# A change to a kernel

A Trainium2 kernel in Tile. Each change is traced through the code before it is run; then its result is given, and at the end why.

## The inputs

From the reference program:

~~~python
D_MODEL = 1024
BATCH = 1
SEQ = 512
DEPTH = 1
PLE_DIM = 256
NORM_EPS = 1e-6
DA_HEADS = 4
DA_HEAD_DIM = 64
DA_V_DIM = 2 * DA_HEAD_DIM
DA_QK = DA_HEADS * 2 * DA_HEAD_DIM
DA_WIDTH = DA_HEADS * DA_V_DIM
DA_IN_WIDTH = 2 * DA_QK + DA_WIDTH
ROPE_THETA = 500000.0
ROT_DIM = DA_HEAD_DIM // 4
Q_BLOCK = 128
RW_HEAD = 64
RW_WIDTH = D_MODEL - DA_WIDTH
RW_HEADS = RW_WIDTH // RW_HEAD
DECAY_LORA = 64
AAA_LORA = 64
GATE_LORA = 128
RW_IN_WIDTH = 3 * RW_WIDTH + DECAY_LORA + AAA_LORA + GATE_LORA
RW_GN_EPS = 64e-5
IN_WIDTH = DA_IN_WIDTH + RW_IN_WIDTH
PEER_HEADS = 8
N_KEYS = 128
N_EXPERTS = N_KEYS * N_KEYS
PEER_TOPK = 16
PEER_QDIM = 256
PEER_HALF = PEER_QDIM // 2
TOKEN_BLOCK = 128
kernel_name = "hymba_diffattn_rwkv7_peer_block"
~~~

The reference program's inputs, by name, type and shape:

~~~text
x: float32 [1, 512, 1024]
p: float32 [1, 1, 512, 256]
positions: int32 [1, 512]
norm_mix_g: float32 [1, 1024]
w_in: float32 [1, 1024, 3328]
lam_q1: float32 [1, 64]
lam_k1: float32 [1, 64]
lam_q2: float32 [1, 64]
lam_k2: float32 [1, 64]
da_subln_g: float32 [1, 128]
rw_mu: float32 [1, 1792]
rw_w0: float32 [1, 512]
rw_w_up: float32 [1, 64, 512]
rw_a0: float32 [1, 512]
rw_a_up: float32 [1, 64, 512]
rw_g_up: float32 [1, 128, 512]
rw_k_k: float32 [1, 512]
rw_k_a: float32 [1, 512]
rw_r_k: float32 [1, 8, 64]
rw_ln_g: float32 [1, 512]
rw_ln_b: float32 [1, 512]
w_out: float32 [1, 1024, 1024]
norm_ffn_g: float32 [1, 1024]
peer_w_q: float32 [1, 1024, 2048]
peer_sub_keys: float32 [1, 8, 2, 128, 128]
peer_u: float32 [1, 16384, 1024]
peer_v: float32 [1, 16384, 1024]
norm_ple_g: float32 [1, 1024]
ple_gate_w: float32 [1, 1024, 1024]
ple_proj_w: float32 [1, 256, 1024]
norm_final_g: float32 [1024]
~~~

## The kernel

This version passes the check below. Parts that the changes do not touch are left out, as marked.

~~~python
import math
from contextlib import ExitStack
import numpy as np
import concourse.bass as bass
import concourse.tile as tile
from concourse import mybir
F32 = mybir.dt.float32
F32R = mybir.dt.float32r
F16 = mybir.dt.float16
I32 = mybir.dt.int32
U32 = mybir.dt.uint32
AF = mybir.ActivationFunctionType
OP = mybir.AluOpType
AX = mybir.AxisListType
PSUM = bass.MemoryType.PSUM
T = 512
D = 1024
NB = 4
KC = 8
RW0 = 1536
LORA0 = 3072
NEG = -3.0e38
EPS = 1e-6
# ... lines 24 to 33 stand in the diff
class Kernel:
    def __init__(self, tc, a, dbg=None):
        self.tc, self.nc, self.a = tc, tc.nc, a
        self.dbg = dbg or {}
        self.flip = 0
    def debug(self, name, src, dst=None):
        if name in self.dbg:
            self.nc.sync.dma_start(self.a[name] if dst is None else dst, src)
# ... lines 42 to 50 left out
    def pool(self, ctx, name, bufs=1, **kw):
        if kw.get("space") != bass.MemoryType.DRAM:
            kw["reuse_waits"] = "tile"
        return ctx.enter_context(self.tc.tile_pool(name=name, bufs=bufs, **kw))
    def load_bcast(self, pool, name, n, **kw):
        t = pool.tile([128, n], F32, name="b_" + name, **kw)
        self.nc.sync.dma_start(t, bcast_row(self.a[name], n))
        return t
    def rsqrt(self, pool, x, cols, name):
        nc = self.nc
        half = pool.tile([128, cols], F32, name=name + "h")
# ... lines 62 to 67 left out
        for _ in range(3):
# ... lines 69 to 76 left out
    def behind(self, i, first):
        self.tc.add_manual_dep(i.ins, first.ins.name, mybir.DependencyInfo(
# ... lines 79 to 85 left out
    def split_later(self, hi, lo, src, eng=None, g=None):
        nc = self.nc
        eng = eng or nc.vector
# ... lines 89 to 98 left out
    def split(self, *args, **kw):
        self.split_later(*args, **kw)()
    def transpose_split(self, psum, xn, hi, lo, t0=0, k_to=0, tag="tp"):
        nc = self.nc
        nk = xn.shape[1] // 128
        for k0 in range(0, nk, 4):
            kn = min(4, nk - k0)
            ps = psum.tile([128, 4, 128], F32, name="tps", tag=tag)
            for k in range(kn):
                nc.tensor.transpose(ps[:, k, :], xn[:, (k0 + k) * 128:(k0 + k + 1) * 128], self.ident)
            d = slice(k_to + k0, k_to + k0 + kn)
            self.split(hi[:, d, t0:t0 + 128], lo[:, d, t0:t0 + 128], ps[:, :kn, :])
    def fetch(self, src, pattern=None):
        raw = self.wp.tile([128, D], F32, name="wraw", tag="raw", bufs=3)
        n = 1
        for x in src.shape[1:]:
            n *= x
        self.nc.sync.dma_start(raw[:, :n] if len(src.shape) == 2 else
                               raw[:, :n].rearrange("p (k n) -> p k n", k=src.shape[1]), src)
        return raw[:, :n]
    def halves_of(self, n):
        whi = self.wp.tile([128, D], F32R, name="whi", tag="hi", bufs=2)
        wlo = self.wp.tile([128, D], F32R, name="wlo", tag="lo", bufs=2)
        return whi[:, :n], wlo[:, :n]
    def halves(self, raw, eng=None):
        whi, wlo = self.halves_of(raw.shape[1])
        self.split(whi, wlo, raw, eng)
        return whi, wlo
    def stream(self, w, c0, n, nk=KC, eng=None, g=None):
        for k in range(0, nk, 2):
            raw = self.fetch(w[k * 128:(k + 2) * 128, c0:c0 + n].rearrange("(k p) n -> p k n", k=2))
            if g is None:
                hi, lo = self.halves(raw, eng)
            else:
                hi, lo = self.halves_of(raw.shape[1])
            for j in range(2):
                s = slice(j * n, (j + 1) * n)
# ... lines 136 to 142 stand in the diff
            if midway and k == nk // 2:
                midway()
            for b in range(NB):
                s = slice(b * 128, b * 128 + 128)
                o = accs[b][:, :n]
# ... lines 148 to 155 stand in the diff
            raw = self.fetch(w[k * 128:(k + 1) * 128, :])
            if k < 2:
                hi, lo = self.halves_of(raw.shape[1])
            else:
                hi = pool.tile([128, D], F32R, name=f"rhi{k}")
                lo = pool.tile([128, D], F32R, name=f"rlo{k}")
            self.split(hi, lo, raw, eng[k % len(eng)] if eng else None, None if g is None else g[:, k:k + 1])
            out.append((hi, lo))
        return out
    def proj_block(self, psum, hi, lo, w, consume, bufs=4):
        for e in range(2):
            self.proj_parts(psum, [(hi, lo, e)], w, [lambda ps: consume(e, ps)], bufs)
    def proj_parts(self, psum, parts, w, consumers, bufs=4):
        nc = self.nc
        outs = [psum.tile([128, 512], F32, name="accr", tag="acc", bufs=bufs) for _ in parts]
        for k, (whi, wlo) in enumerate(w):
            for o, (hi, lo, e) in zip(outs, parts):
                d = slice(512 * e, 512 * e + 512)
                hk, lk = (x[k // 4][:, k % 4] if isinstance(x, list) else x[:, k] for x in (hi, lo))
                nc.tensor.matmul(o, hk, whi[:, d], start=(k == 0), stop=False)
                nc.tensor.matmul(o, hk, wlo[:, d], start=False, stop=False)
                nc.tensor.matmul(o, lk, whi[:, d], start=False, stop=(k == len(w) - 1))
        for o, consume in zip(outs, consumers):
            consume(o)
# ... lines 180 to 247 left out
    def rope_tables(self, pool, tmp):
# ... lines 249 to 262 left out
        def f(name):
            return tmp.tile([128, n], F32, name=name)
        def parts(v, bits, k=3):
# ... lines 266 to 291 left out
        for step, nme in ((2.0 ** 20, "h2"), (2.0 ** 9, "h1")):
            h = high(x0, step, nme)
            c = parts(math.remainder(step, 2 * math.pi), 12)
            y = f(nme + "y")
            nc.vector.tensor_scalar(y, h, c[0] / step, None, op0=OP.mult)
            reduce(y, nme)
            for cc in c[1:]:
                nc.vector.scalar_tensor_tensor(y, h, cc / step, y, op0=OP.mult, op1=OP.add)
# ... lines 300 to 309 left out
        w = f("xw")
        nc.vector.tensor_scalar(x0, x0, math.pi / 2, None, op0=OP.add)
        nc.vector.tensor_scalar(w, x0, math.pi, -2 * math.pi, op0=OP.is_gt, op1=OP.mult)
        nc.vector.tensor_add(x0, x0, w)
# ... lines 314 to 322 stand in the diff
        zt = {}
        mu = self.p2("mu")
        nc.sync.dma_start(mu[:, :n], bcast_row(self.a["rw_mu"][:, g0:g0 + n], n))
        def consume(b, ps):
            z = self.p2("z")
            zt[b] = z
            nc.scalar.activation(z[:, :n], ps, AF.Copy, scale=rs[:, b:b + 1])
            zp = self.p2("zp")
# ... lines 331 to 338 left out
            nc.gpsimd.tensor_tensor(o, z[:, :n], zp[:, :n], op=OP.add)
            zs[b] = o
        return zs, consume
    def rw_keys(self, k):
        nc, sm, p2 = self.nc, self.small, self.p2
        kk = p2("kk")
        self.behind(nc.vector.tensor_mul(kk, k, self.k_k), self.last_lo)
        sq = p2("ksq")
        self.behind(nc.scalar.activation(sq, kk, AF.Square), self.last_hi)
        nr = sm.tile([128, 8], F32, name="knr")
        nc.vector.tensor_reduce(nr, sq.rearrange("p (h i) -> p h i", h=8), axis=AX.X, op=OP.add)
        nr = self.rsqrt(sm, nr, 8, "knx")
        nc.vector.tensor_scalar(nr, nr, 1e12, None, op0=OP.min)
        kk3 = kk.rearrange("p (h i) -> p h i", h=8)
        nc.vector.tensor_tensor(kk3, kk3, nr[:, :, None].to_broadcast([128, 8, 64]), op=OP.mult)
        return kk
    def rw_prepare(self, b, psum, r, k, v, kk, lx, st):
        nc = self.nc
        ident, sm, p2, p4 = self.ident, self.small, self.p2, self.p4
        st["v"] = v
        nc.scalar.activation(lx[:, 0:64], lx[:, 0:64], AF.Tanh)
        nc.scalar.activation(lx[:, 128:256], lx[:, 128:256], AF.Sigmoid)
        pt = psum.tile([128, 3, 128], F32, name="ptl", tag="tp")
        nc.tensor.transpose(pt[0:64, 0, :], lx[:, 0:64], ident)
        nc.tensor.transpose(pt[0:64, 1, :], lx[:, 64:128], ident)
        nc.tensor.transpose(pt[:, 2, :], lx[:, 128:256], ident)
# ... lines 365 to 367 left out
        st["lg"] = sm.tile([128, 128], F32, name="lg", bufs=NB)
        nc.vector.tensor_copy(st["lg"], pt[:, 2, :])
        p1 = psum.tile([128, 512], F32, name="plw", tag="mm")
        nc.tensor.matmul(p1, lw[:, 0, :], self.w_up, start=True, stop=True)
        sw = p2("sw")
        nc.scalar.activation(sw, p1, AF.Sigmoid)
        pa = psum.tile([128, 512], F32, name="pla", tag="mm")
        nc.tensor.matmul(pa, lw[:, 1, :], self.a_up, start=True, stop=True)
        aa = p2("aa")
        nc.scalar.activation(aa, pa, AF.Sigmoid)
        pc = psum.tile([128, 512], F32, name="pcum", tag="mm")
        nc.tensor.matmul(pc, self.tri_le, sw, start=True, stop=True)
        e_in, e_inv, e_ex, e_end = p2("e_in"), p2("e_inv"), p2("e_ex"), p2("e_end")
        nc.vector.scalar_tensor_tensor(e_ex, sw, EXPH, pc, op0=OP.mult, op1=OP.add)
# ... lines 382 to 384 left out
        pr = psum.tile([128, 512], F32, name="prem", tag="mm")
        nc.tensor.matmul(pr, self.tri_gt, sw, start=True, stop=True)
        nc.scalar.activation(e_end, pr, AF.Exp)
        pp = psum.tile([128, 4, 4], F32, name="ppc", tag="tp")
        for m in range(4):
            nc.tensor.matmul(pp[:, m, :], sw[:, m * 128:(m + 1) * 128], self.chunk_ind, start=True, stop=True)
        st["pc"] = sm.tile([128, 4, 4], F32, name="pcc", bufs=NB)
        nc.scalar.activation(st["pc"], pp, AF.Exp)
        yield
        ka = p2("ka")
        nc.vector.scalar_tensor_tensor(ka, aa, 1.0, self.k_a, op0=OP.subtract, op1=OP.mult)
        k2 = k
        nc.vector.scalar_tensor_tensor(k2, ka, 1.0, k, op0=OP.add, op1=OP.mult)
        bon = p2("bon")
        nc.gpsimd.tensor_tensor(bon, r, k2, op=OP.mult)
        nc.gpsimd.tensor_tensor(bon, bon, self.r_k, op=OP.mult)
        st["bonus"] = sm.tile([128, 8], F32, name="bonus", bufs=NB)
        nc.vector.tensor_reduce(st["bonus"], bon.rearrange("p (h i) -> p h i", h=8), axis=AX.X, op=OP.add)
# ... lines 403 to 405 left out
        nc.vector.tensor_mul(rt, r, e_in)
        nc.vector.tensor_mul(aa, aa, kk)
        yield
        bh, kh = p2("bh"), p2("kh")
        nc.gpsimd.tensor_tensor(bh, aa, e_end, op=OP.mult)
        nc.gpsimd.tensor_tensor(kh, k2, e_end, op=OP.mult)
        nc.sync.dma_start(self.d_bh[b], bh)
        nc.sync.dma_start(self.d_kh[b], kh)
        be, kt = aa, k2
        nc.vector.tensor_mul(be, aa, e_inv)
        nc.vector.tensor_mul(kt, k2, e_inv)
        yield
        art = p4("art", [128, 4, 2, 128])
        bet, ktt = p2("beT"), p2("ktT")
        st["rtT"] = p2("rtT", [128, 4, 128])
        for src, dst in ((be, bet), (al, art[:, :, 0, :]), (rt, art[:, :, 1, :]), (kt, ktt)):
# ... lines 422 to 424 left out
            if dst is bet or dst is ktt:
                nc.scalar.activation(dst, pt.rearrange("p m t -> p (m t)"), AF.Copy)
            else:
                nc.scalar.activation(dst, pt, AF.Copy)
                if src is rt:
                    nc.vector.tensor_copy(st["rtT"], pt)
        yield
        aab, aak, ark = (p4(x, [128, 8, 128]) for x in ("aab", "aak", "ark"))
        st["arb"] = p4("arb", [128, 8, 128])
        for lhs, d0, d1 in ((bet, aab, st["arb"]), (ktt, aak, ark)):
            for m2 in range(2):
                for s in range(2):
# ... lines 437 to 442 left out
                    h = slice(4 * m2 + s, 4 * m2 + s + 3, 2)
                    nc.vector.tensor_tensor(d0[:, h, :], ps[:, :, 0, :],
                                            self.mask2[:, None, 0, :].to_broadcast([128, 2, 128]), op=OP.mult)
                    nc.vector.tensor_tensor(d1[:, h, :], ps[:, :, 1, :],
                                            self.mask2[:, None, 1, :].to_broadcast([128, 2, 128]), op=OP.mult)
            yield
            if lhs is bet:
                for c in range(4):
                    q = slice(32 * c, 32 * c + 32)
                    ad = self.ad[b // 2]
                    dst = bass.AP(tensor=ad.tensor, offset=ad.offset + (b % 2 * 32 + c * 8) * 1024,
                                  ap=[[32, 32], [1024, 8], [1, 32]])
                    nc.sync.dma_start(dst, aab[q, :, 32 * c:32 * c + 32])
        for x, dram in ((aak, self.d_xg[b][:, 512:1024]), (ark, self.d_yk[b])):
            pg = psum.tile([128, 8, 64], F32, name="pg", tag="mm")
            for h in range(8):
                nc.tensor.matmul(pg[:, h, :], x[:, h, :], v[:, h * 64:h * 64 + 64], start=True, stop=True)
            g = p2("akv")
            nc.scalar.activation(g, pg.rearrange("p h v -> p (h v)"), AF.Copy)
            nc.sync.dma_start(dram, g)
# ... lines 463 to 482 stand in the diff
        nc.gpsimd.memset(tt, 0.0)
        for c in range(4):
            q = slice(32 * c, 32 * c + 32)
            td = self.td[b // 2]
            src = bass.AP(tensor=td.tensor, offset=td.offset + (b % 2 * 32 + c * 8) * 1024,
                          ap=[[32, 32], [1024, 8], [1, 32]])
# ... lines 489 to 498 stand in the diff
            for h in range(4):
                d = slice((4 * q + h) * 64, (4 * q + h) * 64 + 64)
# ... lines 501 to 506 stand in the diff
            pm = psum.tile([128, 4, 64], F32, name="pmt", tag="mm")
            for h in range(8):
                m, o = h // 2, 64 * (h % 2)
                nc.tensor.matmul(pm[o:o + 64, m, :], wu[q, 0, h, :], st["bh"][q, h * 64:h * 64 + 64],
                                 start=True, stop=True)
            nc.scalar.activation(mt[:, c, :, :], pm, AF.Copy)
        st["mt"] = mt
        pr = psum.tile([128, 4, 128], F32, name="prp", tag="mm")
        for h in range(8):
            m, o = h // 2, 64 * (h % 2)
            nc.tensor.matmul(pr[o:o + 64, m, :], wu[:, 0, h, :], st["arb"][:, h, :], start=True, stop=True)
        nc.vector.tensor_tensor(st["rtT"], pr, st["rtT"], op=OP.add)
        st["rp"] = st["rtT"]
    def rw_states(self, b, st, s_in, psum):
        nc = self.nc
        st["s"] = []
        s = s_in
        for c in range(4):
# ... lines 525 to 542 stand in the diff
            else:
                for h in range(8):
                    m, o = h // 2, 64 * (h % 2)
                    nc.tensor.matmul(ps[o:o + 64, m, :], st["mt"][o:o + 64, c, m, :], s[o:o + 64, m, :],
                                     start=False, stop=(m == 3), skip_group_check=True)
                nc.vector.tensor_tensor(new, s, st["pc"][:, :, c, None].to_broadcast([128, 4, 64]), op=OP.mult)
                nc.vector.tensor_tensor(new, ps, new, op=OP.add)
            s = new
            yield
        st["after"] = s
    def rw_out(self, b, st, psum, out):
        nc = self.nc
        sm = self.small
        p3 = psum.tile([128, 512], F32, name="plg", tag="mm")
        nc.tensor.matmul(p3, st["lg"], self.g_up, start=True, stop=True)
        g = self.p2("rwg")
        nc.scalar.activation(g, p3, AF.Copy)
        bv = self.p2("bv", [128, 8, 64])
        nc.gpsimd.tensor_tensor(bv, st["v"].rearrange("p (h v) -> p h v", h=8),
                                st["bonus"][:, :, None].to_broadcast([128, 8, 64]), op=OP.mult)
# ... lines 563 to 565 left out
        yk = st["yk"].rearrange("p (h v) -> p h v", h=8)
        for par in range(2):
            py = psum.tile([128, 4, 64], F32, name="py", tag="mm")
# ... lines 569 to 582 left out
        nc.vector.tensor_reduce(mean, y, axis=AX.X, op=OP.add)
# ... lines 584 to 588 left out
        nc.vector.tensor_reduce(var, sq, axis=AX.X, op=OP.add)
# ... lines 590 to 616 left out
    def da_block(self, b, qT, kT, vs, psum, out):
        nc = self.nc
        nk = (b + 1) * 128
        sm = self.small
        av = []
        for h in range(4):
# ... lines 623 to 636 left out
            nc.vector.scalar_tensor_tensor(p[0][:, :nk], p[1][:, :nk], st[:, 3:4], p[0][:, :nk], op0=OP.mult,
                                           op1=OP.add)
# ... lines 639 to 641 left out
            if h % 2 == 0:
                ah2 = self.p4("ah", [128, 2, 4, 128])
            ah = ah2[:, h % 2]
            nc.scalar.activation(ah[:, :b + 1, :], pt[:, :b + 1, :], AF.Copy)
            av.append(ah)
            yield
        po = psum.tile([128, 4, 128], F32, name="po", tag="acc", bufs=4)
# ... lines 649 to 653 left out
        sq = self.p2("osq", [128, 4, 128])
        nc.scalar.activation(sq, po, AF.Square)
        nc.vector.tensor_reduce(ss, sq, axis=AX.X, op=OP.add)
        r = self.rstd(sm, ss, 128, EPS, cols=4, name="ors")
# ... lines 658 to 663 stand in the diff
        with ExitStack() as ctx:
            dram = self.pool(ctx, "mx_dram", space=bass.MemoryType.DRAM)
            self.ad = [dram.tile([64, 1024], F32, name=f"ad{i}") for i in range(2)]
            self.td = [dram.tile([64, 1024], F32, name=f"td{i}") for i in range(2)]
            self.d_xg = [dram.tile([128, 1024], F32, name=f"d_xg{b}") for b in range(NB)]
            self.d_bh, self.d_kh, self.d_yk = ([dram.tile([128, 512], F32, name=f"d_{x}{b}") for b in range(NB)]
                                               for x in ("bh", "kh", "yk"))
            cpool = self.pool(ctx, "mx_const")
            self.small = self.pool(ctx, "mx_small", 2)
            c1 = ExitStack()
            act = self.pool(c1, "mx_act", side="right")
            hi = act.tile([128, KC, T], F32R, name="uhi")
            lo = act.tile([128, KC, T], F32R, name="ulo")
            g = cpool.tile([128, KC], F32, name="g_mix")
            nc.sync.dma_start(g, a["norm_mix_gT"])
            rs = cpool.tile([128, NB], F32, name="r_mix")
            self.pages = self.pool(ctx, "mx_pages")
            xs = []
            for b in range(NB):
                xs.append(self.p4("x"))
                nc.sync.dma_start(xs[b], a["x"][b * 128:b * 128 + 128, :])
                self.transpose_split(psum, xs[b], hi, lo, b * 128, tag="mm")
            def row_scales():
                for b in range(NB):
                    ssb = self.small.tile([128, 1], F32, name="ss")
                    self.squares(self.p4("sqs"), xs[b], ssb)
                    self.rms(rs[:, b:b + 1], ssb)
            self.mixer_consts(cpool)
            p2, p4 = self.p2, self.p4
            zs = {}
            for tag, c0, n in (("k", 512, 512), ("l", 1536, 256), ("r", 0, 512), ("v", 1024, 512)):
                z, consume = self.shift_group(rs, (lambda: self.small.tile([128, 256], F32, name="zsl", bufs=NB))
                                              if tag == "l" else (lambda: p2("zs")), c0, n)
                self.proj(psum, hi, lo, w, RW0 + c0, n, consume, g=g, midway=None if zs else row_scales)
                zs[tag] = z
                if tag == "r":
                    kks = [self.rw_keys(zs["k"][b]) for b in range(NB)]
            self.rope_tables(cpool, cpool)
            self.lambdas(cpool)
            qT, kT, vs = {}, [p4(f"kT{i}", [128, 2, T]) for i in range(2)], {}
            def eat_q(b, ps):
                z = p2("z")
                nc.scalar.activation(z, ps, AF.Copy, scale=rs[:, b:b + 1])
                qT[b] = p2("qT", [128, 4, 128])
                self.da_prepare(b, z, qT[b], psum)
            def eat_k(b, ps):
                z = p2("z")
                nc.scalar.activation(z, ps, AF.Copy, scale=rs[:, b:b + 1])
                self.da_prepare(b, z, kT, psum)
            def eat_v(b, ps):
                vs[b] = p2("dav")
# ... lines 715 to 729 stand in the diff
            post = self.pool(ctx, "mx_post", side="right")
            self.late_consts(cpool)
            def rw():
                s = None
                for b in range(NB):
                    self.rw_solved(b, sts[b], post, psum)
                    yield
                    yield from self.rw_states(b, sts[b], s, psum)
                    s = sts[b]["after"]
                    self.rw_out(b, sts[b], psum, ocat[b][:, 512:1024])
                    yield
            def da():
                for b in range(NB):
# ... lines 743 to 760 stand in the diff
        with ExitStack() as ctx:
            act = self.pool(ctx, "op_act")
            w = self.resident(act, a["w_out"], range(2), (nc.vector, nc.gpsimd))
            for b in range(NB):
                nc.sync.dma_start(h[b], a["x"][b * 128:b * 128 + 128, :])
            for b in range(NB):
                hi, lo = first if b == 0 else (act.tile([128, KC, 128], F32R, name=f"o{x}{b}") for x in ("hi", "lo"))
                self.transpose_split(psum, ocat[b][:, 0:512], hi, lo, tag="mm")
                self.transpose_split(psum, ocat[b][:, 512:1024], hi, lo, k_to=4, tag="mm")
                if b == 0:
                    w += self.resident(act, a["w_out"], range(2, KC), (nc.vector, nc.gpsimd))
                def eat(e, ps):
                    d = slice(512 * e, 512 * e + 512)
                    nc.vector.tensor_tensor(h[b][:, d], ps, h[b][:, d], op=OP.add)
                    scr = act.tile([128, 512], F32, name="sqo", bufs=2)
                    nc.scalar.activation(scr, h[b][:, d], AF.Square, accum_out=ss[:, b, e:e + 1])
                self.proj_block(psum, hi, lo, w, eat)
    def top16(self, tmp, src, n, vals, idx):
        nc = self.nc
        nc.vector.max(vals[:, 0:8], src)
        nc.vector.max_index(idx[:, 0:8], vals[:, 0:8], src)
        rest = tmp.tile([128, n], F32, name=f"rest{n}", bufs=2)
        nc.vector.match_replace(rest, vals[:, 0:8], src, NEG)
        nc.vector.max(vals[:, 8:16], rest)
        nc.vector.max_index(idx[:, 8:16], vals[:, 8:16], rest)
    def retrieve(self, hi, lo, pool):
# ... lines 787 to 789 left out
        runs, n = [], 0
# ... lines 791 to 795 left out
        with ExitStack() as ctx:
            qp = self.pool(ctx, "q_t", 2)
            tmp = self.pool(ctx, "q_tmp", 2)
            sc = self.pool(ctx, "q_sc", 2, space=PSUM)
            keys = qp.tile([128, 16, 128], F32, name="keys", bufs=1)
# ... lines 801 to 807 left out
                    accs = [psum.tile([128, 512], F32, name=f"accq{j}", tag="acc") for j in range(4)]
# ... lines 809 to 845 left out
        for i, ni, nj, at in runs:
# ... lines 847 to 867 left out
    def peer(self, outer, acc0, hdram, rp, hi, lo, xn0, u2, close):
        tc, nc, a = self.tc, self.nc, self.a
        NT = T - 128
        GS = 2.0 ** 14
        GRP, TB, AHEAD, ROWS = 64, 8, 42, 4
# ... lines 873 to 875 left out
        PAGE = PR * NT
        NQ = NT // TB
        flat = "p h k -> p (h k)"
        with ExitStack() as ctx:
            dram = self.pool(ctx, "pe_dram", space=bass.MemoryType.DRAM)
            wp = self.wp
            cst, slots, cp, gp = [None] * 4
            outs, weights, cs = {}, {}, {}
            ahead = [dram.tile([128, NT], F32, name=f"ahead{n}") for n in range(AHEAD)]
            def fetch(tick):
                kind, c = tick
                src = a["ple_gate_w"][c * 128:(c + 1) * 128, :] if kind == "T" else a["peer_uT"][c].rearrange("p k j -> p (k j)") if kind == "H" else \
                    a["peer_v"][c * 128:c * 128 + 128, :]
                weights[tick] = self.fetch(src)
            def halves(tick):
                kind, c = tick
                raw = weights[tick]
                weights[tick] = self.halves_of(raw.shape[1])
                if kind == "T":
                    return self.split_later(*weights[tick], raw, nc.vector, g_ple[:, c:c + 1])
                return self.split_later(*weights[tick], raw,
                                        nc.gpsimd if kind == "H" or c < AHEAD - 1 else nc.vector)
# ... lines 898 to 908 left out
                    g = rp.tile([128, D], F32, name="row", bufs=ROWS)[:, :NT]
# ... lines 910 to 943 left out
            first = gates[:, PAGE:].rearrange("p (i t) -> p i t", i=GRP)
# ... lines 945 to 961 left out
                it = rp.tile([128, D], F32, name="row", bufs=ROWS)[:, :NT].bitcast(I32)
# ... lines 963 to 1004 left out
            def combine(c, psum, among=()):
                vhi, vlo = weights.pop(("V", c))
                chi, clo = cs.pop(c)
                for b in range(NB - 1):
                    s = slice(b * 128, b * 128 + 128)
                    if c == 0:
                        for e in range(2):
                            outs[b, e] = psum.tile([128, 512], F32, name=f"po{b}{e}", tag=f"po{b}{e}")
# ... lines 1013 to 1033 left out
                    row = rp.tile([128, D], F32, name="row", bufs=ROWS)
# ... lines 1035 to 1064 left out
            with tc.manual_schedule():
# ... lines 1066 to 1075 left out
                for i in range(AHEAD, len(ticks)):
# ... lines 1077 to 1079 left out
                        r = rp.tile([128, D], F32, name="row", bufs=ROWS)
# ... lines 1081 to 1091 left out
                    else:
# ... lines 1093 to 1106 left out
                                use()
                            first_half(0, "hid")
                            first_half(1, "g")
                        combine(n, ph, ready)
# ... lines 1111 to 1132 stand in the diff
            inner.enter_context(tc.manual_schedule())
            act = self.pool(ctx, "t_act")
            tmp = self.pool(ctx, "t_tmp", 2)
            gate = a["ple_gate_w"]
            w = {0: begun[0]}
            raws = dict(enumerate(begun))
            for k in range(3, KC):
                raws[k] = act.tile([128, D], F32, name=f"graw{k}")
                nc.sync.dma_start(raws[k], gate[k * 128:(k + 1) * 128, :])
# ... lines 1142 to 1148 stand in the diff
            ss = [act.tile([128, 4], F32, name=f"ssf{b}") for b in range(NB)]
            accs = {}
            banks = iter([f"po{b}{e}" for b in (0, 1, 2, 0, 1) for e in range(2)])
            def weight(k, eng=None):
                w[k] = [act.tile([128, D], F32R, name=f"g{x}{k}") for x in ("hi", "lo")]
                self.split(*w[k], raws[k], eng, g=g[:, k:k + 1])
            def add(b):
                for e in range(2):
                    d = slice(512 * e, 512 * e + 512)
                    nc.vector.tensor_tensor(h[b][:, d], outs[b - 1, e], h[b][:, d], op=OP.add)
            def squares(b):
                ssb = tmp.tile([128, 1], F32, name="ss")
                nc.scalar.activation(tmp.tile([128, D], F32, name="sqs", bufs=1), h[b], AF.Square, accum_out=ssb)
                self.rms(rs[:, b:b + 1], ssb)
            def part(b, c0, n, ks, order):
                for k in ks:
                    if k == order[0]:
                        accs[b, c0] = psum.tile([128, 512], F32, name="accr", tag=next(banks))[:, :n]
                    o, d = accs[b, c0], slice(c0, c0 + n)
                    hk, lk = (x[k // 4][:, k % 4] if isinstance(x, list) else x[:, k] for x in hs[b])
# ... lines 1169 to 1171 left out
            def eat(b, c0, n, i):
                d = slice(c0, c0 + n)
                sg = tmp.tile([128, 512], F32, name="psg")[:, :n]
                last = nc.scalar.activation(sg, accs.pop((b, c0)), AF.Sigmoid, scale=rs[:, b:b + 1])
                if (b, c0 + n) == (NB - 1, D):
                    self.behind(nc.scalar.activation(tmp.tile([128, 1], F32, name="early"), self.eps, AF.Sqrt), last)
                nc.vector.tensor_mul(sg, sg, pp[b][:, d])
                nc.vector.tensor_add(h[b][:, d], h[b][:, d], sg)
                nc.scalar.activation(sg, h[b][:, d], AF.Square, accum_out=ss[b][:, i:i + 1])
# ... lines 1181 to 1201 left out
            for b in range(1, NB):
# ... lines 1203 to 1208 left out
                for k in (2 * b + 2, 2 * b + 3):
                    if k < KC:
                        weight(k, nc.gpsimd if k == KC - 1 else nc.vector)
            for k in (6, 7):
                for c0 in (0, 512):
                    part(0, c0, 512, (k,), order)
# ... lines 1215 to 1217 left out
            for i, c0 in enumerate((0, 512)):
                eat(0, c0, 512, i)
            finish(0, 2)
            for b in range(1, NB):
                cuts = ((0, 512), (512, 512)) if b < NB - 1 else ((0, 512), (512, 256), (768, 256))
                for i, (c0, n) in enumerate(cuts):
                    part(b, c0, n, order, order)
                    eat(b, c0, n, i)
                finish(b, len(cuts))
    def build(self):
        nc, a = self.nc, self.a
# ... lines 1229 to 1234 stand in the diff
                def tile(s, *args, **kw):
                    s.pool = s.pool or self.pool(octx, "ocat", side="right")
                    return s.pool.tile(*args, **kw)
            late = Late()
            mctx = ExitStack()
            mpsum = self.pool(mctx, "mx_psum", 2, space=PSUM)
            ocat = self.mixers(late, mpsum)
            hp = self.pool(ctx, "h")
            h = [hp.tile([128, D], F32, name="h0")]
# ... lines 1244 to 1246 left out
            h += [hx.tile([128, D], F32, name=f"h{b}") for b in range(1, NB)]
            ictx = ExitStack()
            inp = self.pool(ictx, "n2_in", 2)
            g = self.load_bcast(inp, "norm_ffn_g", D, bufs=1)
# ... lines 1251 to 1258 stand in the diff
                dhi = sp.tile([128, KC, T - 128], F32R, name="u2dhi")
                dlo = sp.tile([128, KC, T - 128], F32R, name="u2dlo")
                xn0 = sp.tile([128, D], F32, name="xn0")
                qctx = ExitStack()
                qp = self.pool(qctx, "u2", side="right")
                hi = qp.tile([128, KC, T], F32R, name="u2hi")
                lo = qp.tile([128, KC, T], F32R, name="u2lo")
                with ExitStack() as c3:
                    psum = self.pool(c3, "n2_ps", 2, space=PSUM)
                    for b in range(NB):
                        r = inp.tile([128, 1], F32, name="r")
                        nc.vector.tensor_add(r, ss[:, b, 0:1], ss[:, b, 1:2])
                        self.rms(r, r)
                        xn = xn0 if b == 0 else inp.tile([128, D], F32, name="xn")
# ... lines 1273 to 1279 stand in the diff
                hctx.close()
                rows = self.pool(ctx, "rows")
# ... lines 1282 to 1288 stand in the diff
    def c(x):
        return np.ascontiguousarray(x)
    o = {
        "x": c(arr("x").reshape(T, D)),
        "pT": c(arr("p").reshape(T, 256).T),
        "positions": c(arr("positions").reshape(NB, 128).T),
# ... lines 1295 to 1304 left out
        "peer_uT": c(arr("peer_u")[0].reshape(128, 128, KC, 128).transpose(0, 3, 2, 1)),
# ... lines 1306 to 1330 left out
~~~

## The check

Each version is built for the chip and then run in the instruction-level simulator with its race detector on. The run must end, and the outputs must be finite and agree with the reference within bounds. A version can fail by a data race, a semaphore race, a deadlock, NaN or inf, wrong values, a read of memory that it has not written, or a refusal by the build. The simulator fills memory that was never written with NaN and refuses most reads of bytes that still belong to an earlier tile. Tile gives a tile its slot at its first write; tiles of one tag take their slots in the order in which the code first writes them, while other ready work may be reordered; a deadlock over slots is found when the kernel is built.

## Change 1, to the kernel above

~~~diff
--- before.py
+++ after.py
@@ -24,10 +24,12 @@
 LAM_INIT = 0.8 - 0.6 * math.exp(-0.3 * 0)
 EXPH = math.exp(-0.5)
 NKEY = 128
-PREPARE = (0, "q", 1, 2, "k", 3, "v")
-PACE = (0, 0, 1, 4)
+WEAVE = (0, (1, 1, 1, 1, 1, 1, 0, 0), (1, 1, 1, 1, 1, 1, 0, 0), (1, 1, 1, 1, 1, 1, 0, 0), (1, 1, 1, 1, 1, 1, 0, 0))
+PACE = (0, 0, 4, 4)
 STEPS = 4
-DA0 = (3, (2,))
+DA0 = (1, (0,))
+PLE0 = (0, 1, 2, 3)
+PLE1 = (2, (0,))
 DA1 = (1, (0,))
 def bcast_row(ap, n):
     return bass.AP(tensor=ap.tensor, offset=ap.offset, ap=[[0, 128], [1, n]])
@@ -136,7 +138,10 @@
                 if g is not None:
                     self.split(hi[:, s], lo[:, s], raw[:, s], eng, g[:, k + j:k + j + 1])
                 yield k + j, hi[:, s], lo[:, s]
-    def proj(self, psum, hi, lo, w, c0, n, consume, nk=KC, eng=None, g=None, midway=None):
+    def proj(self, *args, **kw):
+        for _ in self.proj_steps(*args, **kw):
+            pass
+    def proj_steps(self, psum, hi, lo, w, c0, n, consume, nk=KC, eng=None, g=None, midway=None):
         nc = self.nc
         accs = [psum.tile([128, 512], F32, name=f"acc{b}", tag="acc", bufs=4) for b in range(NB)]
         for k, whi, wlo in self.stream(w, c0, n, nk, eng, g):
@@ -148,8 +153,11 @@
                 nc.tensor.matmul(o, hi[:, k, s], whi, start=(k == 0), stop=False)
                 nc.tensor.matmul(o, hi[:, k, s], wlo, start=False, stop=False)
                 nc.tensor.matmul(o, lo[:, k, s], whi, start=False, stop=(k == nk - 1))
+            if k < nk - 1:
+                yield
         for b in range(NB):
             consume(b, accs[b][:, :n])
+        yield
     def resident(self, pool, w, ks, eng=None, g=None):
         out = []
         for k in ks:
@@ -314,9 +322,9 @@
         nc.vector.tensor_scalar(x0, x0, lim, -lim, op0=OP.min, op1=OP.max)
         nc.scalar.activation(self.cos.rearrange("p b j -> p (b j)"), x0, AF.Sin)
     def p2(self, name, shape=(128, 512), dt=F32):
-        return self.pages.tile(list(shape), dt, name=name, tag="p2", bufs=32)
+        return self.pages.tile(list(shape), dt, name=name, tag="p2", bufs=28)
     def p4(self, name, shape=(128, 1024), dt=F32):
-        return self.pages.tile(list(shape), dt, name=name, tag="p4", bufs=12)
+        return self.pages.tile(list(shape), dt, name=name, tag="p4", bufs=14)
     def shift_group(self, rs, alloc, g0, n):
         nc = self.nc
         zs = {}
@@ -463,20 +471,25 @@
             yield
     def rw_solve(self, half):
         nc = self.nc
-        if half == 0:
-            self.sol = [self.p4(x, [128, 32, 32]) for x in ("sol_u", "sol_x", "sol_p")]
-        q = slice(64 * half, 64 * half + 64)
-        u, x, pr = (y[q] for y in self.sol)
-        nc.sync.dma_start(u.rearrange("p s t -> p (s t)"), self.ad[half])
+        u = self.p4("sol_u", [128, 32, 32])
+        x, pr = (self.p2(y, [128, 16, 32]) for y in ("sol_x", "sol_p"))
+        uf, xf = (y.rearrange("p s t -> p (s t)") for y in (u, x))
         nc.gpsimd.memset(x, 0.0)
-        xf = x.rearrange("p s t -> p (s t)")
-        nc.gpsimd.memset(xf[:, 0:1024:33], 1.0)
+        for par in range(2):
+            q = slice(64 * par, 64 * par + 64)
+            nc.sync.dma_start(uf[q], self.ad[half])
+            nc.gpsimd.memset(xf[q, par:512:34], 1.0)
+        nc.gpsimd.memset(uf[:, 0:1024:33], 1.0)
         for t in range(1, 32):
-            nc.vector.tensor_tensor(pr[:, :t, :t], x[:, :t, :t],
-                                    u[:, None, :t, t].to_broadcast([64, t, t]), op=OP.mult)
-            nc.vector.tensor_reduce(x[:, :t, t], pr[:, :t, :t], axis=AX.X, op=OP.add)
+            n, m = (t + 1) // 2, t + 1
+            nc.vector.tensor_tensor(pr[:, :n, :m], x[:, :n, :m], u[:, None, :m, t].to_broadcast([128, n, m]),
+                                    op=OP.mult)
+            nc.vector.tensor_reduce(x[:, :n, t], pr[:, :n, :m], axis=AX.X, op=OP.add)
             yield
-        nc.sync.dma_start(self.td[half], xf)
+        td = self.td[half]
+        for par in range(2):
+            dst = bass.AP(tensor=td.tensor, offset=td.offset + 32 * par, ap=[[1024, 64], [64, 16], [1, 32]])
+            nc.sync.dma_start(dst, x[64 * par:64 * par + 64])
     def rw_solved(self, b, st, post, psum):
         nc = self.nc
         tt = self.p4("tt", [128, 8, 128])
@@ -489,10 +502,18 @@
             nc.sync.dma_start(tt[q, :, 32 * c:32 * c + 32], src)
         xg = self.p4("xg", [128, 2, 512])
         nc.sync.dma_start(xg.rearrange("p x c -> p (x c)"), self.d_xg[b])
-        st["bh"], st["kh"], st["yk"] = self.p2("bhr"), self.p2("khr"), self.p2("ykr")
+        st["bh"], st["yk"] = self.p2("bhr"), self.p2("ykr")
         nc.sync.dma_start(st["bh"], self.d_bh[b])
-        nc.sync.dma_start(st["kh"], self.d_kh[b])
         nc.sync.dma_start(st["yk"], self.d_yk[b])
+        st["bk"], st["uv"] = self.p4("bk", [128, 2, 512]), self.p4("uv", [128, 2, 512])
+        for o in range(2):
+            for i, x in enumerate((self.d_bh[b], self.d_kh[b])):
+                nc.sync.dma_start(st["bk"][64 * o + 32 * i:64 * o + 32 * i + 32],
+                                  bass.AP(tensor=x.tensor, offset=x.offset + o * 32 * 512,
+                                          ap=[[512, 32], [64 * 512, 2], [1, 512]]))
+        for c in range(4):
+            o = 64 * (c % 2) + 32
+            nc.sync.dma_start(st["uv"][o:o + 32, c // 2], st["v"][32 * c:32 * c + 32])
         wu = post.tile([128, 2, 8, 64], F32, name="wu", bufs=2)
         for q in range(2):
             ps = psum.tile([128, 4, 2, 64], F32, name="pwu", tag="mm")
@@ -501,6 +522,9 @@
                 nc.tensor.matmul(ps[:, h, :, :], tt[:, 4 * q + h, :], xg[:, :, d], start=True, stop=True)
             nc.scalar.activation(wu[:, :, 4 * q:4 * q + 4, :], ps.rearrange("p h x v -> p x h v"), AF.Copy)
         st["wu"] = wu
+        for c in range(4):
+            o = 64 * (c % 2)
+            nc.sync.dma_start(st["uv"][o:o + 32, c // 2], wu[32 * c:32 * c + 32, 1].rearrange("p h v -> p (h v)"))
         mt = self.p4("mt", [128, 4, 4, 64])
         for c in range(4):
             q = slice(32 * c, 32 * c + 32)
@@ -525,18 +549,13 @@
             st["s"].append(s)
             if b == NB - 1 and c == 3:
                 break
-            q = slice(32 * c, 32 * c + 32)
+            q = slice(64 * (c % 2), 64 * (c % 2) + 64)
             ps = psum.tile([128, 4, 64], F32, name="pst", tag="tp")
             last = s is None
             for h in range(8):
-                m, o = h // 2, 64 * (h % 2)
-                nc.tensor.matmul(ps[o:o + 64, m, :], st["bh"][q, h * 64:h * 64 + 64], st["wu"][q, 1, h, :],
-                                 start=(m == 0), stop=False, skip_group_check=True)
-            for h in range(8):
-                m, o = h // 2, 64 * (h % 2)
-                nc.tensor.matmul(ps[o:o + 64, m, :], st["kh"][q, h * 64:h * 64 + 64],
-                                 st["v"][q, h * 64:h * 64 + 64],
-                                 start=False, stop=last and m == 3, skip_group_check=True)
+                m, o, d = h // 2, 64 * (h % 2), slice(h * 64, h * 64 + 64)
+                nc.tensor.matmul(ps[o:o + 64, m, :], st["bk"][q, c // 2, d], st["uv"][q, c // 2, d],
+                                 start=(m == 0), stop=last and m == 3, skip_group_check=True)
             new = self.p2("state", [128, 4, 64])
             if s is None:
                 nc.vector.tensor_copy(new, ps)
@@ -658,6 +677,22 @@
         for h in range(4):
             nc.vector.scalar_tensor_tensor(out[:, h * 128:h * 128 + 128], po[:, h, :], r[:, h:h + 1], self.subln,
                                            op0=OP.mult, op1=OP.mult)
+    def ple_proj(self, psum):
+        a = self.a
+        w = [self.halves(self.fetch(a["ple_proj_w"][k * 128:(k + 1) * 128, :]), self.nc.gpsimd) for k in range(2)]
+        hi, lo = (self.p4(f"p{x}", [128, 2, T], F32R) for x in ("hi", "lo"))
+        raw = self.fetch(a["pT"].rearrange("(k p) t -> p k t", k=2))
+        self.split(*(x.rearrange("p k t -> p (k t)") for x in (hi, lo)), raw, self.nc.gpsimd)
+        yield
+        for b in range(NB):
+            s = slice(b * 128, b * 128 + 128)
+            for e in range(2):
+                def eat(ps):
+                    o = self.p2("pp")
+                    self.nc.scalar.activation(o, ps, AF.Copy)
+                    self.nc.sync.dma_start(self.pd[b][:, 512 * e:512 * e + 512], o)
+                self.proj_parts(psum, [(hi[:, :, s], lo[:, :, s], e)], w, [eat])
+                yield
     def mixers(self, ocat_pool, psum):
         tc, nc, a = self.tc, self.nc, self.a
         w = a["w_in"]
@@ -715,15 +750,21 @@
                 nc.scalar.activation(vs[b], ps, AF.Copy, scale=rs[:, b:b + 1])
             sts = [{} for b in range(NB)]
             solve = self.rw_solve(0)
-            for step in PREPARE:
-                if isinstance(step, int):
-                    b = step
-                    for _ in self.rw_prepare(b, psum, zs["r"][b], zs["k"][b], zs["v"][b], kks[b], zs["l"][b], sts[b]):
-                        for _ in range(PACE[b]):
-                            next(solve, None)
-                else:
-                    i = "qkv".index(step)
-                    self.proj(psum, hi, lo, w, 512 * i, 512, (eat_q, eat_k, eat_v)[i], g=g)
+            def projections():
+                for i, eat in enumerate((eat_q, eat_k, eat_v)):
+                    yield from self.proj_steps(psum, hi, lo, w, 512 * i, 512, eat, g=g)
+            ahead = projections()
+            for _ in range(WEAVE[0]):
+                next(ahead, None)
+            for b in range(NB):
+                for i, _ in enumerate(self.rw_prepare(b, psum, zs["r"][b], zs["k"][b], zs["v"][b], kks[b], zs["l"][b],
+                                                      sts[b])):
+                    for _ in range(PACE[b]):
+                        next(solve, None)
+                    for _ in range(WEAVE[1 + b][i % len(WEAVE[1 + b])]):
+                        next(ahead, None)
+            for _ in ahead:
+                pass
             c1.close()
             ocat = [ocat_pool.tile([128, D], F32, name=f"ocat{b}") for b in range(NB)]
             ocat_pool.first = [ocat_pool.tile([128, KC, 128], F32R, name=f"o{x}0") for x in ("hi", "lo")]
@@ -743,18 +784,23 @@
                     yield from self.da_block(b, qT[b], kT, vs, psum, ocat[b][:, 0:512])
             for _ in solve:
                 pass
-            solve, rw, da = self.rw_solve(1), rw(), da()
+            solve, rw, da, ple = self.rw_solve(1), rw(), da(), self.ple_proj(psum)
             for i in range(-(-31 // STEPS)):
+                if i in PLE0:
+                    next(ple, None)
                 for _ in range(STEPS):
                     next(solve, None)
                 next(rw, None)
                 if i % DA0[0] in DA0[1]:
                     next(da, None)
             for i, _ in enumerate(rw):
+                if i % PLE1[0] in PLE1[1]:
+                    next(ple, None)
                 if i % DA1[0] in DA1[1]:
                     next(da, None)
-            for _ in da:
-                pass
+            for x in (da, ple):
+                for _ in x:
+                    pass
             return ocat
     def out_proj(self, ocat, first, h, ss, psum):
         nc, a = self.nc, self.a
@@ -1111,22 +1157,7 @@
                         if n < AHEAD - 1 and n % 2 and n > 1:
                             use()
         return ph, [acc0] + res, outs, [list(x) for x in zip(*first_T)], g_ple, [weights["T", k] for k in range(3)]
-    def ple_proj(self, tmp, psum, pd):
-        nc, a = self.nc, self.a
-        phi = tmp.tile([128, 2, T], F32R, name="phi", bufs=1)
-        plo = tmp.tile([128, 2, T], F32R, name="plo", bufs=1)
-        pr = tmp.tile([128, 2, T], F32, name="praw", bufs=1)
-        nc.sync.dma_start(pr, a["pT"].rearrange("(k p) t -> p k t", k=2))
-        self.split(phi, plo, pr, nc.gpsimd)
-        w = [self.halves(self.fetch(a["ple_proj_w"][k * 128:(k + 1) * 128, :]), nc.gpsimd) for k in range(2)]
-        for b in range(NB):
-            pp = tmp.tile([128, D], F32, name="pp")
-            def eat(e, ps):
-                nc.scalar.activation(pp[:, 512 * e:512 * e + 512], ps, AF.Copy)
-            s = slice(b * 128, b * 128 + 128)
-            self.proj_block(psum, phi[:, :, s], plo[:, :, s], w, eat, bufs=2)
-            nc.sync.dma_start(pd[b], pp)
-    def tail(self, psum, h, outs, first, g, begun, pd):
+    def tail(self, psum, h, outs, first, g, begun):
         tc, nc, a = self.tc, self.nc, self.a
         with ExitStack() as ctx:
             inner = ExitStack()
@@ -1142,7 +1173,7 @@
             gf = self.load_bcast(act, "norm_final_g", D)
             pp = [act.tile([128, D], F32, name=f"pp{b}") for b in range(NB)]
             for b in range(NB):
-                nc.sync.dma_start(pp[b], pd[b])
+                nc.sync.dma_start(pp[b], self.pd[b])
             rs = act.tile([128, NB], F32, name="r_ple")
             hs = [first] + [[act.tile([128, KC, 128], F32R, name=f"t{x}{b}") for x in ("hi", "lo")]
                             for b in range(1, NB)]
@@ -1229,6 +1260,8 @@
         with ExitStack() as ctx:
             base = self.pool(ctx, "base")
             self.setup(base, self.pool(ctx, "weights"))
+            dram = self.pool(ctx, "dram", space=bass.MemoryType.DRAM)
+            self.pd = [dram.tile([128, D], F32, name=f"pd{b}") for b in range(NB)]
             octx = ExitStack()
             class Late:
                 pool = None
@@ -1251,8 +1284,6 @@
             self.out_proj(ocat, late.first, h, ss, mpsum)
             mctx.close()
             octx.close()
-            dram = self.pool(ctx, "pd_dram", space=bass.MemoryType.DRAM)
-            pd = [dram.tile([128, D], F32, name=f"pd{b}") for b in range(NB)]
             hd = [dram.tile([128, D], F32, name=f"hd{b}") for b in range(1, NB)]
             with ExitStack() as c2:
                 sp = self.pool(c2, "ffn", side="right")
@@ -1273,7 +1304,6 @@
                         for d in (slice(0, 512), slice(512, D)):
                             nc.vector.scalar_tensor_tensor(xn[:, d], h[b][:, d], r, g[:, d], op0=OP.mult, op1=OP.mult)
                         self.transpose_split(psum, xn, hi, lo, b * 128)
-                    self.ple_proj(inp, psum, pd)
                 for b in range(1, NB):
                     nc.sync.dma_start(hd[b - 1], h[b])
                 ictx.close()
@@ -1282,7 +1312,7 @@
                 for src, dst in ((hi, dhi), (lo, dlo)):
                     nc.sync.dma_start(dst.bitcast(F32), src[:, :, 128:].bitcast(F32))
                 left = self.peer(ctx, h[0], hd, rows, dhi, dlo, xn0, (hi, lo, sp), qctx.close)
-            self.tail(*left, pd)
+            self.tail(*left)
 def lay_out(inputs):
     def arr(n):
         return np.ascontiguousarray(np.asarray(inputs[n]))
~~~

### Trace

1. Hunks in order.
- Constants: `PREPARE` gives way to `WEAVE`; `PACE` (0,0,4,4), `DA0` (1,(0,)), new `PLE0`, `PLE1`.
- `proj` becomes a wrapper over the generator `proj_steps`, which holds 4 PSUM tiles of tag `acc` and yields 8 times per projection.
- `p2` bufs 32→28, `p4` bufs 12→14.
- `rw_solve`: per-call `u` (p4), `x`, `pr` (p2, [128,16,32]); rows split by parity over two partition halves; strided write of `td`.
- `rw_solved`: `kh` dropped; new p4 tiles `bk`, `uv`, filled from `d_bh`, `d_kh`, `v`, `wu`.
- `rw_states`: one K=64 matmul per head in place of two K=32.
- `ple_proj`: a generator inside `mixers`; tags `raw`, `hi`, `lo`, p4 `phi`/`plo`, p2 `pp`, `acc`, DRAM `self.pd`.
- `mixers`: projections woven with `rw_prepare`; `ple` woven with `solve`, `rw`, `da`.
- `tail`/`build`: `pd` becomes `self.pd`, allocated early; the old call goes.

2. Space. Pages before: 32·2048 + 12·4096 = 114688 bytes; after: 28·2048 + 14·4096 = 114688. Every new tile lives in existing tags, so nothing grows. PSUM: `acc` 4 banks, `mm` 2, `tp` 2, total 8; `proj_parts` defaults to `bufs=4`, matching the tag.

3. `rw_solve` values. Partition q of half `par` holds row s = 2j+par at `x[:, j]`. The diagonal lies at flat 32j + 2j + par = 34j + par; `par:512:34` gives 16 entries, the last 510 or 511. At step t, n = (t+1)//2, m = t+1, and x[s,t] = sum over k≤t of x[s,k]·u[k,t], with u[t,t] = 1 from `memset(uf[:, 0:1024:33], 1.0)`.
- t=1: n=1. par 0, s=0: u[0,1] + 0·1, as before. par 1, s=1: x[1,0]=0, x[1,1]·1 = 1, diagonal kept.
- t=2: n=1, rows 0 and 1, both below t.
- t=31: n=16, rows up to 30 and 31; row 31 keeps its 1.
For s<t the extra term is x[s,t]=0 at that time. The recurrence is unchanged. Both DMAs together write all 128 partitions of `u`; `x` is fully memset; `pr` is read only over the slice just written. Both SBUF inputs of the `tensor_tensor` start at partition 0. The `td` pattern puts (p, j, t) at 1024p + 64j + 32par + t = 1024p + 32s + t; the two parities cover each element once.

4. When is `ad[0]` read? With `PACE[2]=4` the first `next(solve)` comes after the first yield of block 2. `ad[b // 2]` for b=0,1 is complete by then. `rw_prepare` shows 8 yields (1+1+1+1+2+2), so blocks 2 and 3 offer 64 calls against the 32 needed; `td[0]` is traced during block 3's first step.

5. When is `td[1]` read? The loop runs 8 trips of 4 calls = 32; calls 1–31 end at yields, call 32 (trip 7) traces the two `td` DMAs. `rw` yields per block: 1 + 4 + 1 = 6. Trips 0–5 cover block 0, trips 6 and 7 reach block 1, which reads `td[0]`. Block 2's `rw_solved` comes afterwards, behind the `td[1]` writes.

6. Weave. Each block advances `ahead` 6 times, 24 in all = 3 projections × 8 yields. `eat_q` is traced at call 8 (block 1, i=1), `eat_k` at call 16 (block 2, i=3), `eat_v` at call 24 (block 3, i=5). Do the four `acc` banks block `rw_prepare`? It uses `mm` and `tp` in the printed lines; the tag of `ps` in lines 437–442 is left out. No printed `mm` or `tp` tile is read after the yield that follows its write, so `da_prepare` inserted at a yield finds free slots.

7. `bk` and `uv`. For `bk`, dest partitions 64o+32i.., index k, source rows 32o + 64k + r, which is chunk c = o + 2k. So `bk[64(c%2):+32, c//2]` is bh of chunk c and the next 32 partitions kh. `uv` has `wu[.., 1]` at 64(c%2) and `v` at +32. The K=64 contraction gives bh·u + kh·v, the sum of the two removed loops. c=3: partitions 64–127, index 1, rows 96–127. The 4 DMAs fill `bk`; 8 fill `uv`. Both operands start at partition 0 or 64, are fp32, and the output starts at 0 or 64. Flags: `start=(m == 0)` for h=0 (quadrants 0–1) and h=1 (quadrants 2–3). The Trainium skill's page "PSUM — Partial Sum Buffer" states that the first flag clears the bits of the bank on the written quadrants and later unflagged matmuls overwrite where bits are clear; m=1..3 use disjoint columns, and the `mt` loop then adds.

8. Row tiles into one bank? Within one `ps` all eight new matmuls share `q`, so one row tile. The kept `mt` loop alternates rows 0 and 64, each writing its own quadrants o:o+64. For c odd, h=7 of the new loop (rows 64.., out 64–127) is followed by h=0 (rows 0.., out 0–63): different quadrants. For c even, rows 0–63 write out 64–127 at h=7, then h=0, then h=1 uses rows 64–127 into out 64–127. The page "TensorE: Matmul & The Clock Gate" says matmuls start and end in order, yet the PSUM page warns that row tiles colliding on one bank and quadrant raise an error. Here h=0 of the `mt` loop occupies rows 0–63 between them, after h=7 on the same rows, which separates the pair; the removed loop had rows 0–31 in that place. A residual risk only.

9. `ple_proj`. `halves` takes two `hi` and two `lo` slots, bufs 2; both stay until the last `proj_parts`. The next user of these tags is `resident` in `out_proj`, traced after `ple` is drained by `for x in (da, ple)`. The pT fetch has n = 2·512 = 1024, the third `raw` slot. `hi[:, :, s][:, k]` is [128,128] F32R. `eat` is called inside `proj_parts` before the yield, so `b`, `e` are current. Nine yields: 4 from `PLE0`, the rest later. `self.pd` is written in both halves for b=0..3 before `tail` reads it. `po` (tag `acc`) is consumed with no printed yield; lines 649–653 are left out.

10. Slots of `p4` (14). At trip 0: `kT` 2, `arb` 4, `sol_u` 1, `phi`/`plo` 2 = 9. `rw_solved` adds `tt`, `xg`, `bk`, `uv` = 13; `tt`, `xg` end with the `pwu` matmuls, which need nothing traced later; `mt` makes 14 at worst. `ah2` needs two at once: long-lived 9 + `bk`, `uv`, `mt` = 12, plus 2 = 14. It fits exactly; `arb` of block 0 also frees if the omitted `rw_out` lines do not read it. From trip 6 one `arb` is gone and `bk`, `uv`, `mt` of block 0 are released. p4 tiles in omitted lines cannot be counted.

11. Slots of `p2` (28). At block 0: `zs` r,k,v 12, `kks` 4 = 16; transients peak near 9–10 (`sw`, `aa`, four `e_*`, `ka`, `bon`). Block 1, i=1: 12+1 left, about 7 transients, `eat_q` adds 4 `qT` and `z`: about 25–27. Block 2 holds 8 + 4 (`v`, `rtT`) + 4 `qT` + 2 solve tiles = 18, plus about 9. Trip phase: `v` 4, `rtT` 4, `qT` 4, `dav` 4, solve 2, `bhr`, `ykr`, four states = 24, plus `da`, `rw_out` and `ple_proj` transients, tight. Omitted lines prevent an exact total; the printed ones show no overflow.

12. Forecast. Values, coverage and trace order check out in steps 3–7 and 9. The possible faults, first met first: a slot deadlock at build on `p2` or `p4` (steps 10–11, no spare p4 slot), then a PSUM row-tile conflict (step 8). Neither follows from the printed lines. The riskiest new access is the read of `td[1]`, closed by `range(-(-31 // STEPS))` giving 32 calls before block 2. A pass is expected.

Verdict before the run: it passes the check (chance of passing: 62 in 100).

### Result

The version failed with a data race.

~~~text
PsumBankConflict: PSUM bank conflict (core 0): PE WRITE(pst_2575) and the earlier PE WRITE(pst_2575) both use PSUM bank 7, partitions 0-31, and nothing orders them: the earlier instruction is PE instruction #1062 and engine PE is only synchronized with PE instructions through #1053. PSUM collision: two Tensor Engine matmuls from different row tiles (stationary operands at SBUF partitions 64 and 0, tiling mode 64x64) write the same PSUM bank quadrant (partitions 0-63 and 0-63) without ordering. The PE array runs different row tiles of one tiling mode concurrently; on trn2 this is NRT error 1004 (PSUM_COLLISION) at 4 or more fp32 columns per matmul and silently wrong sums at 1-2 columns.
Prior Instruction I-2582 :  PE Matmult out=[dt.float32@pst_2575_set+192:[[256, 64], [1, 64]]] in=[dt.float32@uv_2412_set+65920:[[1024, 64], [1, 64]], dt.float32@bk_2411_set+65920:[[1024, 64], [1, 64]]] start_tensor_calc=False stop_tensor_calc=False tile_size=(64, 64) tile_position=(64, 0) 
Current Instruction I-2585 :  PE Matmult out=[dt.float32@pst_2575_set:[[256, 64], [1, 64]]] in=[dt.float32@state_2536_set:[[256, 64], [1, 64]], dt.float32@mt_2438_set+256:[[1024, 64], [1, 64]]] start_tensor_calc=False stop_tensor_calc=False tile_size=(64, 64) tile_position=(0, 0) 
~~~

## Trying a fix

Both instructions write `pst_2575`. I-2582 is at rows 64, output offset 192: `bk` offset 65920 = 64·1024 + 6·64, so c=1, h=6 (m=3, o=0) of the new loop. I-2585 is at rows 0, output offset 0: `mt` offset 256 gives c=1, h=0. Both write partitions 0-63 of bank 7. Step 8 compared only h=7 with h=0 and missed h=6; for even c it saw h=7 against h=1, but queue order and an intervening matmul do not separate row tiles. The line that sets `q` to 64 rows brought in the shared 64x64 mode; the removed matmuls had 32 rows. A repair must keep the two loops off one bank. A second PSUM tile does so for both parities and keeps the K=64 loop and its layout.

~~~diff
--- before.py
+++ after.py
@@ -552,19 +552,20 @@
             q = slice(64 * (c % 2), 64 * (c % 2) + 64)
             ps = psum.tile([128, 4, 64], F32, name="pst", tag="tp")
-            last = s is None
             for h in range(8):
                 m, o, d = h // 2, 64 * (h % 2), slice(h * 64, h * 64 + 64)
                 nc.tensor.matmul(ps[o:o + 64, m, :], st["bk"][q, c // 2, d], st["uv"][q, c // 2, d],
-                                 start=(m == 0), stop=last and m == 3, skip_group_check=True)
+                                 start=(m == 0), stop=(m == 3), skip_group_check=True)
             new = self.p2("state", [128, 4, 64])
             if s is None:
                 nc.vector.tensor_copy(new, ps)
             else:
+                pc = psum.tile([128, 4, 64], F32, name="psc", tag="mm")
                 for h in range(8):
                     m, o = h // 2, 64 * (h % 2)
-                    nc.tensor.matmul(ps[o:o + 64, m, :], st["mt"][o:o + 64, c, m, :], s[o:o + 64, m, :],
-                                     start=False, stop=(m == 3), skip_group_check=True)
+                    nc.tensor.matmul(pc[o:o + 64, m, :], st["mt"][o:o + 64, c, m, :], s[o:o + 64, m, :],
+                                     start=(m == 0), stop=(m == 3), skip_group_check=True)
                 nc.vector.tensor_tensor(new, s, st["pc"][:, :, c, None].to_broadcast([128, 4, 64]), op=OP.mult)
                 nc.vector.tensor_tensor(new, ps, new, op=OP.add)
+                nc.vector.tensor_tensor(new, pc, new, op=OP.add)
             s = new
             yield
~~~

`ps` now takes one row tile per chunk, and `pc` pairs rows 0 with outputs 0-63 and rows 64 with outputs 64-127, so no quadrant sees two row tiles. The `mm` tag keeps its 2 banks; `pc` is read before the yield, so no slot cycle shows. The sum gains one addition, with one PSUM input each time. The remaining risk is a fault in `bk`, `uv`, `ple_proj` or page slots that the collision hid. Chance of passing: 80 in 100.

The patched version passed the check.

The pass confirms that, with `mt` products in `pc`, the check finds no unordered pair; no run tested the even-c pair alone, and the patched version was not run on a chip. The patch cures the fault and keeps K=64. It gives up the PSUM accumulation across the two loops and takes an `mm` slot and one vector addition. "A repair must keep the two loops off one bank" is false: giving each output half a single row tile, or putting a wait between the conflicting matmuls, would also meet the rule.

## Why change 1 failed

The Trainium skill's page "PSUM — Partial Sum Buffer" gives the rule: TensorE writes from different row tiles of one tiling mode must not overlap in one bank and quadrant. Queue order alone does not keep them apart. Before the change the 32-row operands kept the removed loops out of the `mt` loop's 64x64 mode. By that page a chip raises error 1004 at these 64 columns when the writes overlap (not run).

The trace in hindsight. Step 8 asked the right question and tested too few pairs. For odd c it compared only neighbours: "h=7 of the new loop ... is followed by h=0 ...: different quadrants".

For even c it found the mirror pair but assumed that h=0 "separates the pair". A matmul in between is no wait, and in-order start and end still allow overlap across row tiles. That mirror pair is likely the same fault (not run); the patched version lacks it. The comparison with the removed loop ignored the tiling mode, and its "rows 0–31" holds for c=0 only: `q = slice(32 * c, 32 * c + 32)` gives rows 64–95 at c=2. So "A residual risk only" is false.

Step 12's "Neither follows from the printed lines" is false for the row tiles. Step 4 miscounted: block 2's 8 yields × 4 give 32 calls, so the write of `td[0]` is traced at block 2's last yield, not in block 3. Step 5's six `rw` yields per block hold for blocks 0 to 2 only: in block 3 the `break` at `c == 3` comes before the yield, which leaves five. Its order for `td[1]` still holds. Step 11's "12+1 left" at block 1 is one short: block 0 leaves both `v` and `rtT`, so it is 12+2. Step 12 also named the read of `td[1]` the riskiest new access; the fault lay in the writes to `pst`.

To carry over. When a change alters the partition range, K or M of matmuls that write one PSUM bank, or adds a matmul to that bank, list for every matmul into it its tile size, operand start partition and output quadrants. Any two of one tiling mode with different row tiles and a shared quadrant conflict unless a wait for the earlier one or an explicit drain lies between, adjacent or not.
